# A change to a kernel

A Trainium2 kernel in raw Bass. Each change is traced through the code before it is run; then its result is given, and at the end why.

## The inputs

From the reference program:

~~~python
D_MODEL = 1024
BATCH = 1
SEQ = 512
DEPTH = 1
DEC_BATCH = 8
DEC_SEQ = 4
PAST_LEN = 2048
PAGE_SIZE = 128
HEAD_DIM = 64
HEADS_PER_GROUP = 8
DIL_GROUPS = ((128, 1), (512, 4), (2048, 16))
N_DIL = len(DIL_GROUPS)
N_ATTN_HEADS = N_DIL * HEADS_PER_GROUP
ATTN_WIDTH = N_ATTN_HEADS * HEAD_DIM
ATTN_OUT = HEADS_PER_GROUP * HEAD_DIM
ROT_DIM = HEAD_DIM // 4
ROPE_THETA = 500000.0
QUERY_BLOCK = 128
CONV_WIDTH = D_MODEL
CONV_K = 3
N_EXPERT_GROUPS = 4
EXPERTS_PER_GROUP = 4
TOP_K_IN_GROUP = 2
D_EXPERT = 512
RMS_EPS = 1e-6
IN_COLS = 3 * CONV_WIDTH + 3 * ATTN_WIDTH + 2 * D_MODEL
kernel_name = 'hybrid_conv_dilattn_hmoe_step'
~~~

The reference program's inputs, by name, type and shape:

~~~text
x_prompt: float32 [1, 512, 1024]
x_sample: float32 [8, 4, 1024]
cache_k1: float32 [1, 8, 128, 8, 64]
cache_v1: float32 [1, 8, 128, 8, 64]
cache_k2: float32 [1, 8, 512, 8, 64]
cache_v2: float32 [1, 8, 512, 8, 64]
cache_k3: float32 [1, 8, 2048, 8, 64]
cache_v3: float32 [1, 8, 2048, 8, 64]
state_conv: float32 [1, 8, 2, 1024]
c_prompt: float32 [1, 1024]
c_sample: float32 [8, 1024]
norm1_g: float32 [1, 1024]
norm2_g: float32 [1, 1024]
normf_g: float32 [1024]
w_ada: float32 [1, 1024, 6144]
b_ada: float32 [1, 6144]
w_in: float32 [1, 1024, 9728]
conv_w: float32 [1, 3, 1024]
w_conv_out: float32 [1, 1024, 1024]
w_attn_out: float32 [1, 512, 1024]
w_o: float32 [1, 1024, 1024]
w_rg: float32 [1, 1024, 4]
b_rg: float32 [1, 4]
w_re: float32 [1, 1024, 16]
b_re: float32 [1, 16]
w1: float32 [1, 4, 4, 1024, 512]
w3: float32 [1, 4, 4, 1024, 512]
w2: float32 [1, 4, 4, 512, 1024]
~~~

## The kernel

This version passes the check below. Parts that the changes do not touch are left out, as marked.

~~~python
from contextlib import ExitStack
import concourse.bass as bass
from concourse import mybir
F32 = mybir.dt.float32
F32R = mybir.dt.float32r
BF16 = mybir.dt.bfloat16
U16 = mybir.dt.uint16
I32 = mybir.dt.int32
ALU = mybir.AluOpType
ACT = mybir.ActivationFunctionType
AX = mybir.AxisListType
P = 128
D = 1024
KC = D // P
SEQ = 512
DEC_B, DEC_T = 8, 4
NS = DEC_B * DEC_T
NT = SEQ + NS
HALF = NT // 2
TILES = SEQ // P
# ... lines 21 to 23 left out
AC = HEADS * HD // P
# ... lines 25 to 28 left out
NE, DE = 16, 512
FC = DE // P
TS = 96
TG = TS // 32
DQ = D // 4
# ... lines 34 to 44 stand in the diff
COL_Q = 3 * D
COL_GC = COL_Q + 3 * GROUPS * AC * P
COL_GA = COL_GC + D
# ... lines 48 to 54 left out
RING = 4
# ... lines 56 to 71 left out
def _build(nc, x_prompt, x_sample, cache_k1, cache_v1, cache_k2, cache_v2, cache_k3, cache_v3,
           state_conv, c_prompt, c_sample, norm1_g, norm2_g, normf_g, w_ada, b_ada, w_in, conv_w,
           w_conv_out, w_attn_out, w_o, w_rg, b_rg, w_re, b_re, w1, w3, w2,
           k_ident, k_tri, k_small, k_ropec, k_ropes, k_maskp, k_masks,
           y_prompt, y_sample, k1_p, v1_p, k2_p, v2_p, k3_p, v3_p, conv_p,
           k1_s, v1_s, k2_s, v2_s, k3_s, v3_s, conv_s):
    caches = ((cache_k1, cache_v1), (cache_k2, cache_v2), (cache_k3, cache_v3))
# ... lines 79 to 85 stand in the diff
        def __init__(self, at):
            self.at = at
        def __call__(self, name, shape, dt=F32):
            n = 2 if dt in (BF16, U16) else 4
            for s in shape[1:]:
                n *= s
            t = nc.alloc_sbuf_tensor_at(name, shape, dt, offset=self.at)
            self.at += -(-n // 32) * 32
            assert self.at <= top, (name, self.at, top)
            return t
# ... lines 96 to 108 left out
    rstd = keep("rstd", [P, 8])
# ... lines 110 to 176 left out
    assert sample_end <= rope_at
    ltok = Region(pTs_at)("ltok", [2 + 2 * DEC_B, D])
    r = Region(kTs_at)
    pTs1 = r("pTs1", [P, 9, P])
    pTn1 = r("pTn1", [GROUPS * NS, P])
    pTs, pTn = (pTs0, pTs1), (pTn0, pTn1)
# ... lines 183 to 189 stand in the diff
    mixLo = r("mixLo", [P, KC, NT], F32R)
    x2_at = r.at
    oHi = r("oHi", [P, AC, NT], F32R)
    oLo = r("oLo", [P, AC, NT], F32R)
    assert r.at >= x2_at + TILES * D * 4
# ... lines 195 to 198 left out
    r = Region(x2_at)
# ... lines 200 to 202 left out
    h2_at = r.at
# ... lines 204 to 213 left out
    cst = r("cst", [P, 96])
# ... lines 215 to 217 left out
    slotf = r("slotf", [P, 2, 5])
    sloti = r("sloti", [P, 2, 5], I32)
    cw = r("cw", [P, 2, 5])
    shx = r("shx", [P, P + NS])
# ... lines 222 to 228 stand in the diff
    rs1 = r("rs1", [P, 12, 5])
    onehot = r("onehot", [P, 4, 5, NE])
    chosen = r("chosen", [P, 5, NE], BF16)
# ... lines 232 to 239 stand in the diff
    e2_0 = r("e2_0", [P, FC, D])
    xa = Region(r.at)("xa", [P, TILES + 1, D])
    xs = r("xs", [P, 2, KC, TS])
    sil = r("sil", [P, TG, P])
    hid = r("hid", [P, TG, P])
    hT = r("hT", [P, FC, TS])
    yq = r("yq", [P, TG, DQ])
    gate4 = r("gate4", [P, DQ])
    assert r.at <= oT_at + 3 * KC * DE * 4 + (TILES + 1) * D * 4
    r.at = oT_at + 3 * KC * DE * 4 + (TILES + 1) * D * 4
    e13_1 = r("e13_1", [P, 2, KC, DE])
# ... lines 251 to 257 stand in the diff
    e13 = (e13_0, e13_1)
    e1, e3 = ([w[:, n] for w in e13] for n in range(2))
    r = Region(base + P * 4)
    gwq = Region(r.at)("gwq", [P, TG, DQ])
    gw = r("gw", [TS, D])
    diag = Region(r.at)("diag", [P, 2, P])
    place = r("place", [TS, NT])
    slotq = r("slotq", [P, 2, 5])
    mine = r("mine", [P, TG])
    chose = r("chose", [P, TG])
    xgl = r("xgl", [TS, HEAD])
# ... lines 269 to 274 left out
    fq = r("fq", [P, TG, 2])
    assert r.at <= oT_at - 64
    r = Region(h2T_at)
    xaT = r("xaT", [P, KC, NT])
    lgr = r("lgr", [P, NT])
    iota = r("iota", [P, TS])
# ... lines 281 to 286 stand in the diff
    accs = r("accs", [NS, 2, D])
    junk3 = r("junk3", [P, D])
    normf = r("normf", [P, D])
    assert r.at <= oT_at + 2 * size
# ... lines 291 to 304 left out
    w1_v = w1[0].rearrange("g e (p t) f -> (g e) p (t f)", t=XT)
    w3_v = w3[0].rearrange("g e (p t) f -> (g e) p (t f)", t=XT)
# ... lines 307 to 311 left out
    ys_v = y_sample.rearrange("b q d -> (b q) d")
    def ada_source(nb, j):
# ... lines 314 to 322 stand in the diff
            g, kv = divmod(j, 3)
            col = COL_Q + GROUPS * AC * P * kv + AC * P * g + P * c
            return win[:, :, col:col + P]
        if m < C0:
            f, j = divmod(m - A0, 3)
            return win[:, :, D * j + P * f:D * j + P * f + P]
        assert m >= D0
        return wo[:, :, P * (m - D0):P * (m - D0) + P]
    def branch_source(j, cols):
# ... lines 332 to 339 left out
    SHIFTS = []
    for g in (2, 1):
# ... lines 342 to 344 left out
        for b in range(DEC_B):
            for kv in range(1 if g == 2 else 2):
                for i in range(parts):
                    src = caches[g][kv][0, b, DEC_T + i * n:DEC_T + (i + 1) * n].rearrange("r h d -> (r h d)")
                    dst = sample_kv[g][kv][0, b, i * n:(i + 1) * n].rearrange("r h d -> (r h d)")
                    SHIFTS.append((dst.rearrange("(x y) -> x y", x=64), src.rearrange("(x y) -> x y", x=64)))
    for kv in range(2):
        src = caches[0][kv][0, :, DEC_T:].rearrange("b r h d -> b (r h d)")
# ... lines 353 to 355 left out
    ZERO_AT = list(range(RING, RING + 36, 4))
    ZERO_N = len(ZERO_AT)
# ... lines 358 to 388 left out
    def kind(m):
# ... lines 390 to 392 left out
    def unit_at(G, slot):
        c, r_ = divmod(G - SLOTS_B, SLOTS_B)
        a, s = divmod(r_, UNIT_SLOTS)
# ... lines 396 to 403 stand in the diff
        cst_in = sem("cst_in")
# ... lines 405 to 483 left out
        late_in = sem("late_in")
# ... lines 485 to 494 left out
        h2_done = sem("h2_done")
        xa_done = sem("xa_done")
        xaT_pe = sem("xaT_pe")
        h2_act = sem("h2_act")
# ... lines 499 to 510 left out
        tab_done = sem("tab_done")
        zrow_done = sem("zrow_done")
# ... lines 513 to 520 stand in the diff
        hT_done = sem("hT_done")
        a_pe = sem("a_pe")
# ... lines 523 to 531 left out
        weigh_done = sem("weigh_done")
# ... lines 533 to 558 left out
        def _(sp):
# ... lines 560 to 599 left out
            for m in range(RING, C0):
# ... lines 601 to 613 left out
                if m < SHIFTS_AB + RING:
                    dst, src = SHIFTS[m - RING]
                    sp.dma_start(dst, src).then_inc(shift_out, 16)
                if m in ZERO_AT:
                    if m == ZERO_AT[0]:
                        sp.wait_ge(zrow_done, 1)
                    n0, n1 = (XTILES * (ZERO_AT.index(m) + n) // ZERO_N for n in range(2))
# ... lines 621 to 626 stand in the diff
                sp.dma_start(dst, src).then_inc(raw_in[m % RING], 16)
                cache_units(m)
            def shift_v3(b, j):
                n = (WINDOWS[2] - DEC_T) // 4
                src = cache_v3[0, b, DEC_T + j * n:DEC_T + (j + 1) * n].rearrange("b r h d -> (b r h d)")
                dst = v3_s[0, b, j * n:(j + 1) * n].rearrange("b r h d -> (b r h d)")
                sp.dma_start(dst.rearrange("(x y) -> x y", x=64), src.rearrange("(x y) -> x y", x=64))\
                    .then_inc(shift_out, 16)
            with sp.Fori(0, KC - 1) as f:
                for j in range(RING):
                    shift_v3(bass.ds(f, 1), j)
                    sp.wait_ge(lo_done, 4 * f + (C0 + j + 1))
                    src, dst = branch_source(j, bass.ds(f * P + P, P))
                    sp.dma_start(dst, src).then_inc(raw_in[j], 16)
            for m in range(D0, N_P):
# ... lines 642 to 648 left out
                if m == D0 + RING + 1:
                    sp.wait_ge(g_lo, 2 * KC)
                    sp.wait_ge(prow_out, 48)
                    sp.dma_start(tokt[:, :, :], mod_rows[0:1].to_broadcast([P, 3, D])).then_inc(rows_in, 16)
                    sp.dma_start(toks[:, :, :], mod_rows[1:9].unsqueeze(1).to_broadcast([DEC_B, DEC_T, 3, D]))\
                        .then_inc(rows_in, 16)
                if m == N_P - 2:
# ... lines 656 to 659 left out
                    sp.dma_start(wr[:, :, 0:4], w_rg[0].rearrange("(k p) n -> p k n", p=P)).then_inc(late_in, 16)
                    sp.dma_start(wr[:, :, 4:20], w_re[0].rearrange("(k p) n -> p k n", p=P)).then_inc(late_in, 16)
            sp.dma_start(tri[:, :], k_tri).then_inc(late_in, 16)
# ... lines 663 to 677 stand in the diff
            pairs = sp.value_load(tab[0:1, TABLE:TABLE + 1], min_val=NE // 2, max_val=MAX_PAIRS)
            before_last = sp.value_load(tab[0:1, TABLE + 1:TABLE + 2], min_val=NE // 2 - 1, max_val=MAX_PAIRS - 1)
# ... lines 680 to 703 stand in the diff
            for i, tt in enumerate(LAST_ORDER[1:] + LAST_ORDER[:1]):
                sp.wait_ge(f_y, i + 1)
# ... lines 706 to 716 left out
        def _(pe):
# ... lines 718 to 766 left out
            def project(m, slot, xhi, xlo, t, k_n=KC, free=None, fresh=False, mixed=False):
                if free is not None:
                    pe.wait_ge(bank_free[t], free)
                cols = slice(HALF * t, HALF * t + HALF)
# ... lines 771 to 779 left out
            def keys_values_T(G):
# ... lines 781 to 784 left out
                if kind(m) == "k":
# ... lines 786 to 788 left out
                    src = kT[:, c % 2, g, :]
                else:
# ... lines 791 to 793 left out
                    src = vf[:, :]
                for a in range(TILES):
                    mm = pe.transpose(psum[:, BANK_KV, P * a:P * a + P], src[:, P * a:P * a + P], ident[:, :])
                mm.then_inc(kt_pe if kind(m) == "k" else vt_pe, 1)
# ... lines 798 to 800 left out
                pe.transpose(psum[:, BANK_MISC, 0:P], src[:, at:at + P], ident[:, :]).then_inc(kn_pe, 1)
            def attend(G):
# ... lines 803 to 825 left out
                if u:
# ... lines 827 to 830 left out
                    for i in range(6):
                        g, tile_ = (0, i) if i < TILES else (i - TILES + 1, a)
# ... lines 833 to 969 left out
            def rows_shift(f):
                if f == 5:
                    pe.wait_ge(late_in, 96)
# ... lines 973 to 1021 left out
            router(1, 3, 0, slice(0, SEQ)).then_inc(lr_pe, 1)
            pe.wait_ge(xaT_dve, 3)
            router(0, 4, 256, slice(SEQ, NT))
            router(1, 4, 256, slice(SEQ, NT)).then_inc(lr_pe, 1)
# ... lines 1026 to 1035 left out
            for i in range(2):
                for c in range(2):
                    cols = slice(512 * c, 512 * c + 512)
# ... lines 1039 to 1055 left out
            pe.wait_ge(h2_act, 1)
            fill(1)
            pe.wait_ge(slot_done, 1)
            pe.wait_ge(h2_act, 2)
            for i, tt in enumerate(PICK_ORDER):
                n = P if tt < TILES else NS
                if i == TILES:
                    pe.wait_ge(tab_done, 1)
                    pairs = pe.value_load(tab[0:1, TABLE:TABLE + 1], min_val=NE // 2, max_val=MAX_PAIRS)
                    before_last = pe.value_load(tab[0:1, TABLE + 1:TABLE + 2], min_val=NE // 2 - 1, max_val=MAX_PAIRS - 1)
                if i >= 2:
                    pe.wait_ge(h2_done, i - 1)
# ... lines 1068 to 1074 stand in the diff
            pe.sem_inc(ye_pe, 3)
            def inner(jp, q, g):
                pe.wait_ge(xs_done, 6 * jp + (3 * q + g + 1))
                for k in range(KC):
                    for n in range(4):
                        mm = pe.matmul(psum[32 * n:32 * n + 32, g, 0:2 * P].rearrange("p (w f) -> p w f", w=2),
                                       xs[:, q, k, 32 * g:32 * g + 32], e13[q][:, :, k, P * n:P * n + P],
                                       start=(k == 0), stop=(k == KC - 1))
                mm.then_inc(a_pe, 1)
            def outer(jp, q, g):
                pe.wait_ge(hT_done, 6 * jp + (3 * q + g + 1))
                pe.wait_ge(ye_ev, 6 * jp + (3 * q + g + 1))
                for fc in range(FC):
                    for n in range(4):
                        mm = pe.matmul(psum[32 * n:32 * n + 32, 3 + g, 0:DQ], hT[:, fc, 32 * g:32 * g + 32],
# ... lines 1090 to 1097 stand in the diff
                if last:
                    pe.wait_ge(hT_done, 6 * jp + (3 * q + 3))
# ... lines 1100 to 1105 left out
                for g in range(TG):
# ... lines 1107 to 1112 left out
            pe.wait_ge(weigh_done, 8 * pairs)
            pe.wait_ge(ye_ev, 6 * pairs + 2)
            for i, tt in enumerate(LAST_ORDER):
# ... lines 1116 to 1120 left out
                for c in range(2):
                    cols = slice(512 * c, 512 * c + 512)
# ... lines 1123 to 1128 left out
        def _(act):
# ... lines 1130 to 1144 left out
            act.activation(rstd[:, :], stat[:, :], ACT.Sqrt).then_inc(sqrt_done, 1)
            act.wait_ge(rec_done, 1)
            def x_columns(tt):
                n = P if tt < TILES else NS
                act.wait_ge(xT_pe, tt + 1)
                act.activation(xT[:, 4:8, P * tt:P * tt + n],
                               psum[:, 2 * (tt % 2) + 1, :].rearrange("p (k n) -> p k n", n=P)[:, :, 0:n],
                               ACT.Copy).then_inc(xT_ev[1], 1)
            for tt in range(TILES + 1):
                n = P if tt < TILES else NS
                act.activation(xt[0:n, tt, :], xt[0:n, tt, :], ACT.Copy, scale=rstd[0:n, tt:tt + 1]).then_inc(xn_done, 1)
# ... lines 1156 to 1158 left out
            def split_hi(m, slot, count, pe_groups):
# ... lines 1160 to 1162 left out
                act.activation(whi[:, slot], wraw[:, slot], ACT.Copy).then_inc(hi_done, 1)
            def split_hi_at(m):
                split_hi(m, m % RING, 16 * (m // RING + 1), 2 * (m - RING + 1) if m >= RING else None)
            for half in range(2):
# ... lines 1167 to 1169 left out
                for k in range(4 * half, 4 * half + 4):
                    act.activation(hHi[:, k, 0:SEQ], xT[:, k, 0:SEQ], ACT.Identity,
                                   bias=modT[:, k, 0:1], scale=A1[:, k, 0:1]).then_inc(hhi_done, 1)
                    if k == 4 * half:
                        act.wait_ge(hsam_done, half + 1)
                        act.activation(hHi[:, k:k + 4, SEQ:NT], hraw[:, k:k + 4, SEQ:NT], ACT.Copy).then_inc(hhi_done, 1)
# ... lines 1176 to 1179 left out
            def decode(i):
# ... lines 1181 to 1183 left out
                if what == "K":
                    act.wait_ge(ktr_pe, 2 * x + 1)
                    act.activation(kTs[:, 0:8 * P], turned[:, 0:8 * P], ACT.Copy).then_inc(ktr_act, 1)
# ... lines 1187 to 1195 left out
            for G in range(2 * C0):
                m, t = divmod(G, 2)
                decode(G - DEC_G0)
                if G == ROWS_G + 1:
                    act.wait_ge(prow_pe, 1)
                    act.activation(prow[:, :, :], psum[0:9 * KC, BANK_MISC, 0:3 * P].rearrange("p (i n) -> p i n", n=P),
                                   ACT.Copy).then_inc(prow_ev, 1)
                if t == 0:
                    if m + LEAD < C0:
                        split_hi_at(m + LEAD)
                    if 2 <= m < B_P + 2 and kind(m - 2) == "v":
# ... lines 1207 to 1212 left out
                        act.activation(Vt[:, c % 2, :, g, :], psum[:, BANK_KV, :].rearrange("p (a n) -> p a n", n=P),
                                       ACT.Copy).then_inc(vt_ev, 1)
                u = unit_at(G, 2)
                if u:
# ... lines 1217 to 1219 left out
                    act.activation(pT[:, 0, :], score[0][:, 0:KEYS_P], ACT.Copy).then_inc(pt_act, 1)
# ... lines 1221 to 1226 left out
                if kind(m) == "b":
# ... lines 1228 to 1231 left out
                    act.activation(gb[:, t, :], psum[:, t, 0:HALF], ACT.Copy).then_inc(bank_free[t], 1)
                if kind(m) in "qkvu":
# ... lines 1234 to 1248 left out
                    act.activation(dst, psum[:, t, 0:HALF], ACT.Copy).then_inc(bank_free[t], 1)
# ... lines 1250 to 1252 left out
            for n in range(KC):
                act.activation(ybHi[:, n, :], yb[:, n, :], ACT.Copy).then_inc(yo_hi, 1)
# ... lines 1255 to 1257 left out
            for n in range(2):
                act.activation(ltok[:, 512 * n:512 * n + 512], psum[0:18, 6 + n, :], ACT.Copy).then_inc(lt_ev, 1)
            act.wait_ge(so_ev, 4)
            act.wait_ge(new_out, 16 * GROUPS * (AC + 1))
            act.activation(oHi[:, :, :], oT[:, :, :], ACT.Copy).then_inc(yo_hi, 1)
            with act.Fori(0, KC) as f:
                for j in range(RING):
                    split_hi(None, (j + LEAD) % RING, 16 * f + 16 * ((C0 + j + LEAD) // RING + 1), 8 * f + 2 * (C0 + j))
                    for t in range(2):
# ... lines 1267 to 1271 left out
                        act.activation((gsg if j % 2 else gyc)[:, t, :], psum[:, t, 0:HALF],
                                       ACT.Sigmoid if j % 2 else ACT.Copy).then_inc(bank_free[t], 1)
            split_hi_at(D0 + LEAD)
            def channels(k):
                act.wait_ge(xaT_pe, k + 1)
                act.activation(xaT[:, k, 0:SEQ], psum[:, XA_BANK[k], :], ACT.Copy).then_inc(xaT_act, 1)
            for f in range(KC):
                if D0 + LEAD + 1 + f < N_P:
                    split_hi_at(D0 + LEAD + 1 + f)
                if f == KC - 1:
                    act.activation(rstd[:, TILES + 1:8], stat[:, TILES + 1:8], ACT.Sqrt).then_inc(sqrt_done, 1)
# ... lines 1283 to 1295 left out
            act.activation(rstd[:, :], stat[:, :], ACT.Sqrt).then_inc(sqrt_done, 1)
            act.wait_ge(lr_pe, 1)
            act.activation(lgr[:, 0:SEQ], psum[:, 3, :], ACT.Copy).then_inc(moved_act, 1)
            act.wait_ge(lr_pe, 2)
            act.activation(lgr[:, SEQ:NT], psum[:, 4, 256:256 + NS], ACT.Copy).then_inc(moved_act, 1)
            act.wait_ge(rec_done, 2)
            for i in range(2):
                act.activation(diag[:, i, :], ident[:, :], ACT.Copy, scale=rstd[:, 2 + i:3 + i]).then_inc(xn_done, 1)
            for i in range(2):
                act.wait_ge(rt_dve, i + 1)
                if i == 0:
                    act.activation(rt[:, 1], rt[:, 0], ACT.Exp).then_inc(rt_act, 1)
                else:
# ... lines 1309 to 1315 stand in the diff
            before_last = act.value_load(tab[0:1, TABLE + 1:TABLE + 2], min_val=NE // 2 - 1, max_val=MAX_PAIRS - 1)
            def tile(jp, q, last=False):
                for g in range(TG):
                    act.wait_ge(a_pe, 6 * jp + (3 * q + g + 4))
                    act.activation(sil[:, g, :], psum[:, g, 0:P], ACT.Silu).then_inc(sil_done, 1)
                if last:
                    act.wait_ge(weigh_done, 8 * jp + (4 * q + 3))
# ... lines 1323 to 1326 left out
                act.wait_ge(weigh_done, 8 * jp + (4 * q + 5))
# ... lines 1328 to 1341 left out
            act.activation(rstd[:, TILES + 1:8], stat[:, TILES + 1:8], ACT.Sqrt).then_inc(sqrt_done, 1)
# ... lines 1343 to 1356 left out
        def _(dve):
            local = [0]
            def own(ins):
                local[0] += 1
                ins.then_inc(dve_local, 1)
                dve.wait_ge(dve_local, local[0])
# ... lines 1363 to 1390 left out
            def modulate(half):
# ... lines 1392 to 1400 left out
                src = xT[:, ks, SEQ:NT].rearrange("p k (b q) -> p k b q", q=DEC_T)
# ... lines 1402 to 1417 left out
            dve.tensor_scalar(stat[:, :], stat[:, :], 1.0 / D, EPS, ALU.mult, ALU.add).then_inc(ms_done, 1)
            dve.wait_ge(sqrt_done, 1)
            dve.reciprocal(rstd[:, :], rstd[:, :]).then_inc(rec_done, 1)
# ... lines 1421 to 1502 left out
            def decode(i):
# ... lines 1504 to 1514 left out
                if w is not None:
                    half, _, g, rp = kv_units[w]
                    n = 256 if g else P + GROUPS * NS
                    cols = slice(P * TILE0[g, rp], P * TILE0[g, rp] + n)
# ... lines 1519 to 1534 left out
                if what == "O":
                    dve.wait_ge(so_pe, x + 1)
                    for hh in range(2):
                        part = slice(HD * hh, HD * hh + HD)
                        src = psum[part, 4, 0:P].rearrange("p (k j n) -> p k j n", k=AC, j=4)[:, :, :, 4 * hh:4 * hh + 4]
                        dst = oT[part, :, SEQ + 16 * x:SEQ + 16 * x + 16].rearrange("p k (j q) -> p k j q", q=DEC_T)
                        dve.tensor_copy(dst, src).then_inc(so_ev, 1)
            SWAP = [i + 8 if i < 8 else i - 8 if i < 16 else i for i in range(32)]
            for G in range(2 * C0):
# ... lines 1544 to 1616 left out
                elif kind(m) == "c":
                    f = (m - A0) // 3
                    cols = slice(HALF * t, HALF * t + HALF)
# ... lines 1620 to 1628 left out
                elif kind(m) == "b":
                    f = (m - A0) // 3
                    conv(f, 1 + t)
                    for n in range(2) if t == 1 else ():
                        cols = slice(HALF * n, HALF * n + HALF)
                        dve.wait_ge(bank_free[n], m + 1)
                        dve.tensor_tensor(yb[:, f, cols], gb[:, n, :], yv[:, cols], ALU.mult).then_inc(yb_done, 1)
# ... lines 1636 to 1646 left out
            dve.sem_inc(g_m1, 2)
            dve.sem_inc(g_m2, 2)
            with dve.Fori(0, KC) as f:
                for j in range(RING):
                    split_lo((j + LEAD) % RING, 4 * f + (C0 + j + LEAD + 1))
                    for t in range(2):
# ... lines 1653 to 1655 left out
                        if j == 3:
                            cols = slice(HALF * t, HALF * t + HALF)
# ... lines 1658 to 1669 left out
            def residual(f):
# ... lines 1671 to 1675 left out
                cols = slice(P * f, P * f + P)
# ... lines 1677 to 1680 left out
            def scaled(f):
                cols = slice(P * f, P * f + P)
# ... lines 1683 to 1689 left out
            for m in range(D0, N_P):
# ... lines 1691 to 1715 left out
                dve.sem_inc(op_done, 1)
                if f == 5:
                    dve.wait_ge(shw_pe, 1)
                    dve.tensor_copy(shx[:, 0:P], psum[:, 7, 0:1].to_broadcast([P, P])).then_inc(shw_ev, 1)
                    dve.tensor_copy(shx[:, P:P + NS].rearrange("p (b q) -> p b q", q=DEC_T),
                                    psum[:, 7, 1:9].unsqueeze(2).to_broadcast([P, DEC_B, DEC_T])).then_inc(shw_ev, 1)
                if f == 6:
                    dve.wait_ge(late_in, 96)
# ... lines 1724 to 1735 left out
            last = slice(P * (KC - 1), P * KC)
            for tt in range(3, TILES + 1):
                n = P if tt < TILES else NS
                own(dve.tensor_tensor_reduce(out=sqj[0:n, tt, :], in0=x2[0:n, tt, last], in1=x2[0:n, tt, last], scale=1.0,
                                             scalar=0.0, op0=ALU.mult, op1=ALU.add, accum_out=sqp[0:n, tt, KC - 1:KC]))
            own(dve.tensor_reduce(stat[:, 0:TILES + 1], sqp[:, :, :], AX.X, ALU.add))
# ... lines 1742 to 1749 stand in the diff
                                  cst[:, 80:80 + NE].unsqueeze(1).to_broadcast([P, NE, NE]), ALU.is_ge))
            dve.wait_ge(sqrt_done, 3)
            dve.reciprocal(rstd[:, :], rstd[:, :]).then_inc(rec_done, 1)
            dve.wait_ge(rec_done, 2)
# ... lines 1754 to 1761 stand in the diff
                                  rstd[:, 0:TILES].unsqueeze(2).to_broadcast([P, TILES, 20]), ALU.mult))
            own(dve.tensor_tensor(lg[:, 0:TILES, :], lg[:, 0:TILES, :],
                                  brb[:, 0].unsqueeze(1).to_broadcast([P, TILES, 20]), ALU.add))
            own(dve.scalar_tensor_tensor(lg[0:NS, TILES, :], psum[0:NS, 2, 32 * TILES:32 * TILES + 20],
                                         rstd[0:NS, TILES:TILES + 1], brb[0:NS, 1], ALU.mult, ALU.add))
            tok4 = [P, 5, 4]
            rev = cst[:, 0:4].unsqueeze(1).to_broadcast(tok4)
# ... lines 1769 to 1776 left out
            dve.sem_inc(rt_dve, 1)
# ... lines 1778 to 1786 left out
            dve.sem_inc(rt_dve, 1)
# ... lines 1788 to 1802 left out
            dve.wait_ge(late_in, 112)
# ... lines 1804 to 1817 left out
            own(dve.tensor_tensor(ends[:, 5], ends[:, 5], cst[:, 64:64 + NE], ALU.add))
            own(dve.scalar_tensor_tensor(onehot[:, 3], before, float(TS), ends[:, 5].unsqueeze(1).to_broadcast([P, 5, NE]),
                                         ALU.is_ge, ALU.mult))
            own(dve.tensor_tensor(onehot[:, 3], onehot[:, 3], cst[:, 80:80 + NE].unsqueeze(1).to_broadcast([P, 5, NE]),
                                  ALU.add))
            own(dve.scalar_tensor_tensor(onehot[:, 3], onehot[:, 3], float(TS), before, ALU.mult, ALU.add))
            for r_ in range(2):
                own(dve.tensor_tensor(onehot[:, r_], onehot[:, r_], onehot[:, 3], ALU.mult))
# ... lines 1826 to 1835 stand in the diff
                                  cst[:, 16:16 + more], ALU.is_gt))
            own(dve.tensor_reduce(ntile[:, 7:8], ntile[:, 0:more], AX.X, ALU.add))
            own(dve.tensor_scalar(ntile[:, 7:8], ntile[:, 7:8], float(NE // 2), None, ALU.add))
            own(dve.tensor_copy(tab[:, TABLE:TABLE + 1], ntile[0:1, 7:8]))
            own(dve.tensor_scalar(tab[:, TABLE + 1:TABLE + 2], ntile[0:1, 7:8], -1.0, None, ALU.add))
            dve.sem_inc(tab_done, 1)
            normed(TILES)
            shape = [1, TABLE, NE]
            own(dve.tensor_tensor(cmpt[:, :, :], ends[0:1, 4].unsqueeze(1).to_broadcast(shape),
                                  cst[0:1, 32:32 + TABLE].unsqueeze(2).to_broadcast(shape), ALU.is_le))
            def channels_of(rows_):
                return rows_.rearrange("p (i t) -> p t i", t=XT)
            for g in range(TG):
                dve.wait_ge(xgT_pe, g + 1)
                dve.transpose(xs[:, 0, :, 32 * g:32 * g + 32], channels_of(psum[:, 5 + g, 0:DQ])).then_inc(xs_done, 1)
# ... lines 1851 to 1854 left out
            dve.sem_inc(tab_done, 1)
# ... lines 1856 to 1863 left out
            own(dve.tensor_scalar(zs, slots, -1.0, float(ZROW), ALU.mult, ALU.add))
# ... lines 1865 to 1867 left out
            own(dve.tensor_tensor(mine_l[:, :], cst[0:TS, 24:25], ntile[0:TS, 6:7], ALU.add))
            dve.tensor_copy(slotg[:, :, :], slotz[:, :, :]).then_inc(tab_done, 1)
            before_last = dve.value_load(tab[0:1, TABLE + 1:TABLE + 2], min_val=NE // 2 - 1, max_val=MAX_PAIRS - 1)
# ... lines 1871 to 1885 stand in the diff
                    dve.tensor_tensor(chose_l[:, :], mine_l[:, :], xgl[:, 5:6], ALU.is_equal).then_inc(weigh_done, 1)
                    dve.wait_ge(weigh_done, 8 * jp + (4 * q + 2))
                    dve.scalar_tensor_tensor(factor[:, :], xgl[:, 2:4], chose_l[:, 0:1], xgl[:, 0:2], ALU.mult, ALU.add)\
# ... lines 1889 to 1897 stand in the diff
                    dve.wait_ge(a_pe, 6 * jp + (3 * q + g + 4))
                    dve.tensor_tensor(hid[:, g, :], sil[:, g, :], psum[:, g, P:2 * P], ALU.mult).then_inc(hid_done, 1)
# ... lines 1900 to 1902 left out
                       .then_inc(hT_done, 1)
                gated(0)
# ... lines 1905 to 1918 stand in the diff
                    dve.wait_ge(yg_in[TILES], 32)
                    own(dve.tensor_tensor(accs[:, 0], accs[:, 0], accs[:, 1], ALU.add))
                    dve.wait_ge(g_done, 6 * jp + (3 * q + 1))
                    for n in range(2):
                        cols = slice(512 * n, 512 * n + 512)
                        dve.wait_ge(ye_pe, 6 * jp + (3 * q + n + 4))
                        dve.tensor_tensor(yev[:, cols], psum[0:TS, 6 + n, :], gw[:, cols], ALU.mult).then_inc(ye_ev, 1)
# ... lines 1926 to 1931 stand in the diff
                    dve.wait_ge(ye_pe, 6 * jp + (3 * q + g + 4))
                    dve.tensor_tensor(yq[:, g, :], psum[:, 3 + g, 0:DQ], gwq[:, g, :], ALU.mult).then_inc(ye_ev, 1)
            with dve.Fori(0, before_last) as jp:
                for q in range(2):
                    tile(jp, q)
            tile(before_last, 0)
            tile(before_last, 1, last=True)
            dve.wait_ge(late_in, 160)
# ... lines 1940 to 1962 left out
        def _(pool):
            pool.memset(zrow[:, :], 0.0).then_inc(zrow_done, 1)
# ... lines 1965 to 1975 left out
            for G in range(2 * B_P + 8):
                m, t = divmod(G, 2)
                if m < B_P and kind(m) in "qk":
                    R = 4 * (m // 3) + 2 * (m % 3) + t
                    cols = slice(HALF * t, HALF * t + HALF)
# ... lines 1981 to 1985 left out
                    pool.tensor_tensor(t1[:, t, :], rb[:, t, :], ropec[:, cols], ALU.mult).then_inc(rot_done, 1)
# ... lines 1987 to 2023 left out
            for g in range(GROUPS):
                for kv, src in enumerate((kn_rows, vn_rows)):
                    dst = sample_kv[g][kv][0, :, WINDOWS[g] - DEC_T:].rearrange("b q h d -> b (q h d)")
                    pool.dma_start(dst, src[g].rearrange("(b q) n -> b (q n)", q=DEC_T)).then_inc(tail_out, 16)
            pool.wait_ge(lt_ev, 2)
# ... lines 2029 to 2035 stand in the diff
                    pool.wait_ge(xgT_pe, TG)
                for i, tt in enumerate(PICK_ORDER):
                    n = P if tt < TILES else NS
# ... lines 2039 to 2045 stand in the diff
            pool.sem_inc(zrow_done, 1)
            def fetch(dst, r_, tt, op):
                at = bass.IndirectOffsetOnAxis(slotg[0:P if tt < TILES else NS, r_, tt:tt + 1], 0)
                if op == ALU.add and r_ == 1:
                    pool.wait_ge(yg_in[tt], 16)
                pool.indirect_dma_start(dst, None, y_rows, at, compute_op=op).then_inc(yg_in[tt], 16)
# ... lines 2052 to 2104 left out
        own = (new // DEC_T)[None, :] == 4 * half + j[:, None]
# ... lines 2106 to 2140 left out
~~~

## The check

Each version is built for the chip and then run in the instruction-level simulator with its race detector on. The run must end, and the outputs must be finite and agree with the reference within bounds. A version can fail by a data race, a semaphore race, a deadlock, NaN or inf, wrong values, a read of memory that it has not written, or a refusal by the build. The simulator fills memory that was never written with NaN and refuses most reads of bytes that still belong to an earlier tile.

## Change 1, to the kernel above

~~~diff
--- before.py
+++ after.py
@@ -34,11 +34,10 @@
 XT = 8
 MAX_TILES = NE + (2 * NT) // TS
 MAX_PAIRS = (MAX_TILES + 1) // 2
-XTILES = 2 * MAX_PAIRS + 1
-ZROW = XTILES * TS - 1
+XTILES = 2 * MAX_PAIRS
+ZROW = XTILES * TS
 HEAD = 8
-QROW = HEAD + DQ
-ROW = 4 * QROW
+ROW = D + P
 TABLE = 32
 PICK_ORDER = (2, 3, 0, 1, TILES)
 COUNT_STEPS = -(-NT // TS) - 1
@@ -79,7 +78,7 @@
     prompt_kv = ((k1_p, v1_p), (k2_p, v2_p), (k3_p, v3_p))
     sample_kv = ((k1_s, v1_s), (k2_s, v2_s), (k3_s, v3_s))
     x_rows = nc.dram_tensor("x_rows", [XTILES * TS, ROW], F32, kind="Internal").ap()
-    y_rows = x_rows.rearrange("r c -> (r c)")[0:XTILES * TS * D].rearrange("(r d) -> r d", d=D)
+    y_rows = nc.dram_tensor("y_rows", [XTILES * TS + 1, D], F32, kind="Internal").ap()
     base = -(-nc.sbuf_base // 64) * 64
     top = nc.sbuf_top
     class Region:
@@ -183,7 +182,7 @@
     toks_at = top - KC * NT * 4
     toks_at -= toks_at % 32
     assert sample_end <= toks_at
-    zrow = Region(top - 2048 - 64)("zrow", [P, ROW // 2])
+    zrow = Region(top - 2048 - 256)("zrow", [P, ROW // 2])
     ybHi = Region(toks_at)("ybHi", [P, KC, NT], F32R)
     ybLo = Region(yb_at)("ybLo", [P, KC, NT], F32R)
     r = Region(c_region)
@@ -222,7 +221,7 @@
     brb = r("brb", [P, 2, 20])
     tab = r("tab", [1, TABLE + 4], I32)
     r = Region(h2_at)
-    h2 = r("h2", [P, TILES + 1, 4, QROW])
+    h2 = r("h2", [P, TILES + 1, ROW])
     lg_at = r.at
     lg = r("lg", [P, 5, 20])
     rt = r("rt", [P, 14, 5, 4])
@@ -232,8 +231,6 @@
     cmp6 = r("cmp6", [P, NE, COUNT_STEPS])
     ends = r("ends", [P, 7, NE])
     upto = Region(r.at)("upto", [P, NE, NE])
-    cmpt = r("cmpt", [1, TABLE, NE])
-    eidf = r("eidf", [1, TABLE + 16])
     assert r.at <= toks_at
     r = Region(oT_at)
     e13_0 = r("e13_0", [P, 2, KC, DE])
@@ -251,7 +248,10 @@
     h2T_at = r.at
     e2_1 = r("e2_1", [P, FC, D])
     assert r.at <= h2T_at + KC * NT * 4
-    xg = Region(h2_at)("xg", [P, 2, TG, QROW])
+    r = Region(h2_at)
+    xg = r("xg", [P, 2, TG, DQ])
+    heads = r("heads", [P, 2, TG, HEAD])
+    assert r.at <= lg_at
     yev = Region(tokt_at)("yev", [TS, D])
     e2 = (e2_0, e2_1)
     size = KC * DE * 4
@@ -281,6 +281,8 @@
     first = r("first", [P, TILES + 1, TS])
     lowest = r("lowest", [P, TILES + 1])
     counted = r("counted", [P, 96])
+    cmpt = r("cmpt", [1, TABLE, NE])
+    eidf = r("eidf", [1, TABLE + 16])
     assert r.at <= x2_at
     r = Region(oT_at)
     ya = r("ya", [P, 2, 2, D])
@@ -314,9 +316,10 @@
         return wada[:, 2 * j:2 * j + 2, BLOCK * nb:BLOCK * nb + BLOCK]
     def lines(w):
         return w[:, :, :].rearrange("p t f -> p (t f)")
-    def x_source(tile_, r_, cols=slice(0, QROW)):
-        rows_ = x_rows[tile_].rearrange("(g n) c -> n g c", g=TG)
-        return rows_[:, :, QROW * r_ + cols.start:QROW * r_ + cols.stop]
+    def x_source(tile_, r_):
+        return x_rows[tile_].rearrange("(g n) c -> n g c", g=TG)[:, :, DQ * r_:DQ * r_ + DQ]
+    def head_source(tile_):
+        return x_rows[tile_].rearrange("(g n) c -> n g c", g=TG)[:, :, D:D + HEAD]
     def piece_source(m):
         if m < A0:
             c, j = divmod(m, 9)
@@ -396,8 +399,6 @@
         if s != slot or not 0 <= c < AC or a >= TILES:
             return None
         return c * UNITS + a, c, a
-    def quarters(src):
-        return src.rearrange("p (r c) -> p r c", r=4)
     with ExitStack() as ctx:
         def sem(name):
             return ctx.enter_context(nc.semaphore(name))
@@ -513,8 +514,8 @@
         xz_out = sem("xz_out")
         disp_out = sem("disp_out")
         xg_in = [sem("xg_in0"), sem("xg_in1")]
-        e1_in = [sem("e1_in0"), sem("e1_in1")]
-        e3_in = [sem("e3_in0"), sem("e3_in1")]
+        heads_in = [sem("heads_in0"), sem("heads_in1")]
+        e13_in = [sem("e13_in0"), sem("e13_in1")]
         e2_in = [sem("e2_in0"), sem("e2_in1")]
         xgT_pe = sem("xgT_pe")
         xs_done = sem("xs_done")
@@ -621,6 +622,9 @@
                     zdst = x_rows[TS * n0:TS * n1].rearrange("(p r) (o n) -> p (r o) n", p=TS, o=2)
                     zsrc = zrow[0:TS, :].rearrange("p (o n) -> p o n", o=1)
                     sp.dma_start(zdst, zsrc.to_broadcast([TS, 2 * (n1 - n0), ROW // 2])).then_inc(xz_out, 16)
+                    if m == ZERO_AT[0]:
+                        sp.dma_start(y_rows[ZROW:ZROW + 1].rearrange("r (o n) -> (r o) n", o=2), zrow[0:2, 0:D // 2])\
+                            .then_inc(xz_out, 16)
             for m in range(C0, C0 + RING):
                 sp.wait_ge(lo_done, m - RING + 1)
                 src, dst = branch_source(m - C0, slice(0, P))
@@ -663,15 +667,15 @@
             sp.dma_start(cst[:, :], k_small[:, 0:96]).then_inc(late_in, 16)
             sp.dma_start(br[:, 0:4], b_rg.to_broadcast([P, 4])).then_inc(late_in, 16)
             sp.dma_start(br[:, 4:20], b_re.to_broadcast([P, 16])).then_inc(late_in, 16)
-            sp.dma_start(lines(e1[0]), w1_v[0]).then_inc(e1_in[0], 16)
-            sp.dma_start(lines(e3[0]), w3_v[0]).then_inc(e3_in[0], 16)
+            sp.dma_start(lines(e1[0]), w1_v[0]).then_inc(e13_in[0], 16)
+            sp.dma_start(lines(e3[0]), w3_v[0]).then_inc(e13_in[0], 16)
             sp.dma_start(lines(e2[0]), w2_v[0]).then_inc(e2_in[0], 16)
             for j in range(RING):
                 shift_v3(slice(KC - 1, KC), j)
             sp.wait_ge(grp, 2 * N_P)
             sp.dma_start(iota[:, :], k_small[:, 96:96 + TS]).then_inc(late_in, 16)
-            sp.dma_start(lines(e1[1]), w1_v[1]).then_inc(e1_in[1], 16)
-            sp.dma_start(lines(e3[1]), w3_v[1]).then_inc(e3_in[1], 16)
+            sp.dma_start(lines(e1[1]), w1_v[1]).then_inc(e13_in[1], 16)
+            sp.dma_start(lines(e3[1]), w3_v[1]).then_inc(e13_in[1], 16)
             sp.wait_ge(lr_pe, 2)
             sp.dma_start(lines(e2[1]), w2_v[1]).then_inc(e2_in[1], 16)
             sp.wait_ge(tab_done, 2)
@@ -680,24 +684,25 @@
             sp.wait_ge(xgT_pe, TG)
             sp.wait_ge(disp_out, 160)
             for r_ in range(4):
-                sp.dma_start(xg[32 * r_:32 * r_ + 32, 0, :, 0:HEAD], x_source(slice(0, TS), r_, slice(0, HEAD)))\
-                    .then_inc(xg_in[0], 16)
-            for r_ in range(4):
                 sp.dma_start(xg[32 * r_:32 * r_ + 32, 1], x_source(slice(TS, 2 * TS), r_)).then_inc(xg_in[1], 16)
-            sp.dma_start(xgl[:, :], x_rows[bass.ds((2 * before_last + 1) * TS, TS), 0:HEAD]).then_inc(late_in, 16)
-            sp.dma_start(place[:, :], k_small[0:TS, 96 + TS:96 + TS + NT]).then_inc(late_in, 16)
             with sp.Fori(1, pairs) as jp:
                 for q in range(2):
                     e = sp.value_load(tab[0:1, bass.ds(2 * jp + q, 1)], min_val=0, max_val=NE - 1)
-                    sp.wait_ge(weigh_done, 8 * jp + (4 * q - 3))
+                    sp.wait_ge(xs_done, 6 * jp + (3 * q - 3))
                     for r_ in range(4):
                         sp.dma_start(xg[32 * r_:32 * r_ + 32, q], x_source(bass.ds((2 * jp + q) * TS, TS), r_))\
                             .then_inc(xg_in[q], 16)
                     sp.wait_ge(a_pe, 6 * jp + 3 * q)
-                    sp.dma_start(lines(e1[q]), w1_v[bass.ds(e, 1)].rearrange("e p f -> (e p) f")).then_inc(e1_in[q], 16)
-                    sp.dma_start(lines(e3[q]), w3_v[bass.ds(e, 1)].rearrange("e p f -> (e p) f")).then_inc(e3_in[q], 16)
+                    sp.dma_start(lines(e1[q]), w1_v[bass.ds(e, 1)].rearrange("e p f -> (e p) f")).then_inc(e13_in[q], 16)
+                    sp.dma_start(lines(e3[q]), w3_v[bass.ds(e, 1)].rearrange("e p f -> (e p) f")).then_inc(e13_in[q], 16)
+                    sp.wait_ge(weigh_done, 8 * jp + (4 * q - 3))
+                    sp.dma_start(heads[:, q].rearrange("(r n) g c -> r n g c", r=4),
+                                 head_source(bass.ds((2 * jp + q) * TS, TS)).unsqueeze(0).to_broadcast([4, 32, TG, HEAD]))\
+                        .then_inc(heads_in[q], 16)
                     sp.wait_ge(ye_pe, 6 * jp + 3 * q)
                     sp.dma_start(lines(e2[q]), w2_v[bass.ds(e, 1)].rearrange("e p f -> (e p) f")).then_inc(e2_in[q], 16)
+            sp.dma_start(xgl[:, :], x_rows[bass.ds((2 * before_last + 1) * TS, TS), D:D + HEAD]).then_inc(late_in, 16)
+            sp.dma_start(place[:, :], k_small[0:TS, 96 + TS:96 + TS + NT]).then_inc(late_in, 16)
             sp.wait_ge(a_pe, 6 * pairs)
             sp.wait_ge(late_in, 144)
             sp.dma_start(normf[:, :], normf_g.rearrange("(a n) -> a n", a=1).to_broadcast([P, D])).then_inc(late_in, 16)
@@ -1068,7 +1073,7 @@
                 for g in range(TG):
                     for r_ in range(4):
                         mm = pe.matmul(psum[32 * r_:32 * r_ + 32, 5 + g, 0:DQ], first[0:n, tt, 32 * g:32 * g + 32],
-                                       h2[0:n, tt, r_, HEAD:QROW], start=(i == 0), stop=(i == TILES))
+                                       h2[0:n, tt, DQ * r_:DQ * r_ + DQ], start=(i == 0), stop=(i == TILES))
                     if i == TILES:
                         mm.then_inc(xgT_pe, 1)
             pe.sem_inc(a_pe, 3)
@@ -1090,8 +1095,7 @@
                                        e2[q][:, fc, DQ * n:DQ * n + DQ], start=(fc == 0), stop=(fc == FC - 1))
                 mm.then_inc(ye_pe, 1)
             def tile(jp, q, last=False):
-                pe.wait_ge(e1_in[q], 16 * jp + 16)
-                pe.wait_ge(e3_in[q], 16 * jp + 16)
+                pe.wait_ge(e13_in[q], 32 * jp + 32)
                 for g in range(TG):
                     inner(jp, q, g)
                 pe.wait_ge(e2_in[q], 16 * jp + 16)
@@ -1309,7 +1313,7 @@
                     act.activation(rs1[:, 0], rs1[:, 11], ACT.Exp).then_inc(rt_act, 1)
                 act.wait_ge(h2_pe, i + 1)
                 made = psum[:, 6 * i:6 * i + 2, :].rearrange("p b n -> p (b n)")
-                act.activation(h2[:, 2 + i, :, HEAD:QROW], quarters(made), ACT.Copy).then_inc(h2_act, 1)
+                act.activation(h2[:, 2 + i, 0:D], made, ACT.Copy).then_inc(h2_act, 1)
             act.sem_inc(ye_ev, 3)
             act.sem_inc(ye_out, 64)
             act.wait_ge(tab_done, 1)
@@ -1742,8 +1746,8 @@
             dve.tensor_scalar(stat[:, :], stat[:, :], 1.0 / D, EPS, ALU.mult, ALU.add).then_inc(ms_done, 1)
             own(dve.memset(ones_b[:, :], 1.0))
             own(dve.memset(lg[:, :, :], 0.0))
-            own(dve.memset(h2[:, :, :, 0:HEAD], 0.0))
-            own(dve.tensor_copy(h2[:, :, :, 4], cst[:, 24:24 + TILES + 1].unsqueeze(2).to_broadcast([P, TILES + 1, 4])))
+            own(dve.memset(h2[:, :, D:ROW], 0.0))
+            own(dve.tensor_copy(h2[:, :, D + 4], cst[:, 24:24 + TILES + 1]))
             own(dve.tensor_copy(mine[:, :], cst[:, 29:29 + TG]))
             own(dve.tensor_copy(tri_b[:, :], tri[:, :]))
             own(dve.tensor_tensor(upto[:, :, :], cst[:, 80:80 + NE].unsqueeze(2).to_broadcast([P, NE, NE]),
@@ -1754,8 +1758,8 @@
             def normed(tt):
                 n = P if tt < TILES else NS
                 shift = (tokt if tt < TILES else toks)[0:n, 1, :]
-                dve.scalar_tensor_tensor(h2[0:n, tt, :, HEAD:QROW], quarters(xa[0:n, tt, :]), rstd[0:n, tt:tt + 1],
-                                         quarters(shift), ALU.mult, ALU.add).then_inc(h2_done, 1)
+                dve.scalar_tensor_tensor(h2[0:n, tt, 0:D], xa[0:n, tt, :], rstd[0:n, tt:tt + 1], shift, ALU.mult, ALU.add)\
+                    .then_inc(h2_done, 1)
             dve.wait_ge(lg_pe, 1)
             own(dve.tensor_tensor(lg[:, 0:TILES, :],
                                   psum[:, 2, 0:32 * TILES].rearrange("p (t n) -> p t n", n=32)[:, :, 0:20],
@@ -1826,10 +1830,9 @@
             own(dve.tensor_reduce(slotf[:, :, :], onehot[:, 0:2], AX.X, ALU.add))
             own(dve.tensor_copy(sloti[:, :, :], slotf[:, :, :]))
             dve.sem_inc(slot_done, 1)
-            for r_ in range(2):
-                own(dve.tensor_copy(h2[:, 0:TILES, :, 2 * r_], cw[:, r_, 0:TILES].unsqueeze(2).to_broadcast([P, TILES, 4])))
-                own(dve.tensor_copy(h2[0:NS, TILES, :, 2 * r_ + 1], cw[0:NS, r_, TILES:TILES + 1].to_broadcast([NS, 4])))
-            dve.tensor_copy(h2[:, :, :, 5], slotf[:, 0].unsqueeze(2).to_broadcast([P, TILES + 1, 4])).then_inc(weigh_done, 1)
+            own(dve.tensor_copy(h2[:, 0:TILES, D:D + 4:2], cw[:, :, 0:TILES].rearrange("p r t -> p t r")))
+            own(dve.tensor_copy(h2[0:NS, TILES, D + 1:D + 4:2], cw[0:NS, :, TILES]))
+            dve.tensor_copy(h2[:, :, D + 5], slotf[:, 0]).then_inc(weigh_done, 1)
             normed(1)
             more = MAX_PAIRS - NE // 2
             own(dve.tensor_tensor(ntile[:, 0:more], ends[:, 4, NE - 1:NE].to_broadcast([P, more]),
@@ -1871,15 +1874,15 @@
             def tile(jp, q, last=False):
                 nx = 1 - q
                 def chosen_weights():
-                    dve.wait_ge(xg_in[q], 64 * jp + 64)
+                    dve.wait_ge(heads_in[q], 16 * jp + 16)
                     dve.wait_ge(weigh_done, 8 * jp + (4 * q + 1))
-                    dve.tensor_tensor(chose[:, :], mine[:, :], xg[:, q, :, 5], ALU.is_equal).then_inc(weigh_done, 1)
+                    dve.tensor_tensor(chose[:, :], mine[:, :], heads[:, q, :, 5], ALU.is_equal).then_inc(weigh_done, 1)
                     dve.tensor_scalar(mine[:, :], mine[:, :], float(TS), None, ALU.add).then_inc(weigh_done, 1)
                     dve.wait_ge(weigh_done, 8 * jp + (4 * q + 3))
-                    dve.tensor_tensor(fq[:, :, :], xg[:, q, :, 2:4], chose[:, :].unsqueeze(2).to_broadcast([P, TG, 2]),
+                    dve.tensor_tensor(fq[:, :, :], heads[:, q, :, 2:4], chose[:, :].unsqueeze(2).to_broadcast([P, TG, 2]),
                                       ALU.mult).then_inc(weigh_done, 1)
                     dve.wait_ge(weigh_done, 8 * jp + (4 * q + 4))
-                    dve.tensor_tensor(fq[:, :, :], fq[:, :, :], xg[:, q, :, 0:2], ALU.add).then_inc(weigh_done, 1)
+                    dve.tensor_tensor(fq[:, :, :], fq[:, :, :], heads[:, q, :, 0:2], ALU.add).then_inc(weigh_done, 1)
                 def chosen_last():
                     dve.wait_ge(late_in, 144)
                     dve.wait_ge(weigh_done, 8 * jp + (4 * q + 1))
@@ -1889,9 +1892,9 @@
                        .then_inc(weigh_done, 1)
                     dve.tensor_scalar(place[:, :], place[:, :], xgl[:, 4:5], None, ALU.is_equal).then_inc(weigh_done, 1)
                 def next_rows():
-                    dve.wait_ge(xg_in[nx], 64 * jp + (64 * q + 64))
+                    dve.wait_ge(xg_in[nx], 64 * jp + 64)
                     for g in range(TG):
-                        dve.transpose(xs[:, nx, :, 32 * g:32 * g + 32], channels_of(xg[:, nx, g, HEAD:QROW]))\
+                        dve.transpose(xs[:, nx, :, 32 * g:32 * g + 32], channels_of(xg[:, nx, g, :]))\
                            .then_inc(xs_done, 1)
                 def gated(g):
                     dve.wait_ge(sil_done, 6 * jp + (3 * q + g + 1))
@@ -1905,14 +1908,10 @@
                 turned_hidden(0)
                 gated(1)
                 turned_hidden(1)
-                if last:
-                    chosen_last()
-                else:
-                    chosen_weights()
-                    next_rows()
                 gated(2)
                 turned_hidden(2)
                 if last:
+                    chosen_last()
                     dve.wait_ge(yg_in[0], 32)
                     for r_ in range(2):
                         own(dve.tensor_tensor(x2[:, 0, :], x2[:, 0, :], ya[:, 0, r_], ALU.add))
@@ -1926,6 +1925,8 @@
                     own(dve.tensor_tensor(accs[:, 0], accs[:, 0], toks[:, 2, :], ALU.mult))
                     own(dve.tensor_tensor(x2[0:NS, TILES, :], x2[0:NS, TILES, :], accs[:, 0], ALU.add))
                     return
+                next_rows()
+                chosen_weights()
                 dve.wait_ge(ye_out, 128 * jp + (64 * q + 64))
                 for g in range(TG):
                     dve.wait_ge(g_done, 6 * jp + (3 * q + g + 1))
@@ -2029,7 +2030,7 @@
             pool.dma_start(conv_p[0, 0], ltok[0:2, :]).then_inc(conv_out, 16)
             pool.dma_start(conv_s[0].rearrange("b r c -> (b r) c"), ltok[2:18, :]).then_inc(conv_out, 16)
             pool.wait_ge(conv_out, 32)
-            pool.wait_ge(xz_out, 16 * ZERO_N)
+            pool.wait_ge(xz_out, 16 * (ZERO_N + 1))
             pool.wait_ge(slot_done, 2)
             for r_ in range(2):
                 if r_ == 1:
@@ -2039,7 +2040,15 @@
                     pool.wait_ge(weigh_done, 1)
                     pool.wait_ge(*((h2_act, i + 1) if i < 2 else (h2_done, i - 1)))
                     pool.indirect_dma_start(x_rows, bass.IndirectOffsetOnAxis(sloti[0:n, r_, tt:tt + 1], 0),
-                                            h2[0:n, tt].rearrange("p r c -> p (r c)"), None).then_inc(disp_out, 16)
+                                            h2[0:n, tt], None).then_inc(disp_out, 16)
+            pool.wait_ge(disp_out, 160)
+            for q in range(2):
+                pool.dma_start(heads[:, q].rearrange("(r n) g c -> r n g c", r=4),
+                               head_source(slice(TS * q, TS * q + TS)).unsqueeze(0).to_broadcast([4, 32, TG, HEAD]))\
+                    .then_inc(disp_out, 16)
+            pool.wait_ge(disp_out, 192)
+            for q in range(2):
+                pool.sem_inc(heads_in[q], 16)
             pool.wait_ge(tab_done, 3)
             pairs = pool.value_load(tab[0:1, TABLE:TABLE + 1], min_val=NE // 2, max_val=MAX_PAIRS)
             pool.wait_ge(ye_out, 128 * pairs)
~~~

### Trace

1. Hunks in order.
- Constants: XTILES, ZROW and ROW change, and QROW goes.
- `y_rows` becomes its own DRAM tensor.
- `zrow` starts at top - 2304.
- `h2` becomes [P, 5, ROW].
- `cmpt` and `eidf` move to the `h2T_at` region.
- `xg` shrinks and `heads` is new, both at `h2_at`.
- `x_source` changes, `head_source` is new, `quarters` is gone.
- `e1_in`/`e3_in` merge into `e13_in`; `heads_in` is new.
- One zero DMA to `y_rows` is added on `xz_out`.
- SP's expert loop is reordered; the `xgl` and `place` loads follow it.
- PE, ACT and DVE index `h2` flat.
- DVE's `tile` moves `chosen_last`, `chosen_weights` and `next_rows`.
- Pool waits for one more zero DMA and fills `heads` for tiles 0 and 1.

2. Sizes. MAX_TILES = 16 + 1088//96 = 27, MAX_PAIRS = 14, XTILES = 28, ZROW = 2688, ROW = 1152. `x_rows` has 2688 rows and `y_rows` 2689. The largest tile is 27, rows 2592 to 2687. Row 2688 exists only in `y_rows` and receives two runs of 512 floats from `zrow[0:2, 0:D // 2]`. The gather reads only `y_rows`, so the index is in range.

3. Zero fill. The nine x fills use `XTILES * i // 9`, from 0 to 28, and cover every row. `zrow` holds 576 floats, 2304 bytes, ending exactly at `top`. The new DMA follows the `zrow_done` wait. Pool's 16 * 10 = 160 matches ten increments.

4. Is `zrow` still being read when `ybHi` is written? `ybHi` starts at `toks_at` and its 17408 bytes reach over `zrow`. The ordering lies in the unprinted lines before ACT's `ybHi` loop. An unchanged wait for 144 on `xz_out` would not cover ten DMAs, but no such wait is printed. ACT must also have passed `raw_in` waits for pieces issued after m = 36, yet the Trainium skill ("DMA: Bandwidth & Descriptors") says completion is not FIFO per issuing engine, so that alone is no proof. Whether these waits cover the reads of `zrow` stays an open risk.

5. `h2` region. The old `h2` took 5 * 1056 * 4 = 21120 bytes and the new one 23040. `cmpt` (2048) and `eidf` (192) leave, so the asserted end falls by 320. `upto`, 1024 bytes at the end, was formerly covered by `cmpt` and is no longer under the assert. Its end is 704 bytes beyond the old asserted end. Whether that meets `toks` depends on `h2_at`, whose lines are left out. In the other region 2240 bytes are added under `assert r.at <= x2_at`. The total there cannot be formed.

6. `h2` columns. The memset covers 1024:1152. The copy to `D:D + 4:2` is [P, 4, 2] from `cw` turned to p t r. Columns 1024 and 1026 receive the two prompt weights, and 1025 and 1027 the sample ones. Column 1028 is the token number and 1029 `slotf[:, 0]`. These are the old header positions 0 to 5. `weigh_done` still becomes 1 before dispatch. ACT writes `h2[:, 2 + i, 0:D]` and `normed` the others, so each dispatched row is full.

7. Overwriting `h2`. Pool waits `xgT_pe` for TG before its second dispatch round, then `disp_out` 160 before filling `heads`. The PE reads and all ten scatter reads are therefore over. SP waits for the same two before writing `xg`. `xg` takes 6144 bytes and `heads` follows with 192, so they are disjoint.

8. `xg` counts. Tile 0 is transposed from PSUM, so `xg_in[0]` has no initial load. Tile 1 brings `xg_in[1]` to 64. For q = 0, jp = 0, tile 1 needs 64. For q = 1, jp = 0, tile 2 is the first load on `xg_in[0]` and needs 64. At jp = 5, q = 1, tile 12 is the sixth load and needs 384 = 64 * 5 + 64. The changed formula is right.
SP loads tile t after `xs_done` reaches 3t - 3, and t - 1 tiles' transposes give 3(t - 1), which covers tile t - 2.

9. `heads_in` counts. Pool waits 192 on `disp_out`, then adds 16 to each. Could SP's next DMA meet the first wait of 16? It waits `weigh_done` 8jp + 4q - 3, which is 5 for tile 2, and DVE reaches 5 only after its wait on `heads_in[0]`. Tile 3 needs 9, after tile 1's wait. Closed, and the same wait protects the reads of the old `heads[q]`.

10. The `heads` destination is `"(r n) g c -> r n g c"`. Its dim 0 steps 32 partitions and dim 1 one partition. The Trainium skill ("DMA: Bandwidth & Descriptors", rules) says an SBUF-side DMA pattern with a non-leading partition step mis-addresses. Taken literally, on a chip most partitions would keep old `h2` bytes and the gates would be finite but wrong.
Here r and n are adjacent and in order: four steps of 32 with 32 steps of one are exactly one run of 128 partitions, unlike that rule's `(k p)` example, which swaps them. The two sides may also differ in shape, since the `toks` DMA pairs [NS, 3, D] with [8, 4, 3, D]. Whether the destination is folded to 128 is builder behaviour not visible here, so the step leaves a risk. The source broadcast over r gives each 32-partition block the same three headers, as `mine` by g requires.

11. Weights. `e13_in[q]` rises by 32 per pair and PE waits 32jp + 32. The next two DMAs wait `a_pe` 6jp + 3q, which follows PE's earlier wait, so neither can fill the previous count. That `a_pe` value, with 3 preset, means t - 1 tiles are done and buffer q is free.

12. Could SP's order deadlock? Before tile t's `heads` and e2 loads SP waits for tile t - 2's `weigh_done` and then `ye_pe`. Tile t - 2 needs `xg` of t - 1, already issued, its own `heads`, already issued, and its own weights. No cycle. SP's last `ye_pe` wait is 6 * pairs - 3, met by tile 2 * pairs - 3, before the last tile.

13. Tail. `xgl` and `place` now load after the loop, and `late_in` still reads 112, 144, 160 in order. `place` overlays `diag`, last read in the fill phase. `chosen_last` comes after `turned_hidden(2)`; ACT issues all three Silus before its `weigh_done` wait, so `gated(2)` is not blocked. Starting at 8jp + 5, the three increments reach 8 * pairs. `chosen_weights` after `next_rows` adds four, and ACT's wait of 8jp + 4q + 5 is met before DVE waits on `g_done`.

14. Weighing. Every printed count, index and bound closes. The riskiest new access is the `heads` DMA; its ordering is closed by `pool.wait_ge(disp_out, 160)` and `sp.wait_ge(weigh_done, 8 * jp + (4 * q - 3))`, while its partition pattern is sound only if folded to one run of 128. The tenth read of `zrow` and the end of `upto` depend on lines left out. The forecast is a narrow pass. If it fails, a race over `zrow` would be met first, then wrong gate values.

Verdict before the run: it passes the check (chance of passing: 57 in 100).

### Result

The version was refused by the build.

~~~text
AssertionError: Cannot rearrange SBTensorHandle or PSumTensorHandle across different partitions
  line 2147, in kernel: _build(nc, *args)
  line 559, in _build: @block.sync
  line 699, in _: sp.dma_start(heads[:, q].rearrange("(r n) g c -> r n g c", r=4),
~~~

## Trying a fix

Step 10 named this destination. The split `"(r n) g c -> r n g c"` of `heads[:, q]` at line 699 divides its 128 partitions, which the AssertionError refuses; Pool's fill repeats it. Separate 32-partition copies, as for `xg`, need 64 per tile on `heads_in[q]` and 160 + 128 on `disp_out`.

~~~diff
--- before.py
+++ after.py
@@ -697,7 +697,7 @@
                     sp.dma_start(lines(e3[q]), w3_v[bass.ds(e, 1)].rearrange("e p f -> (e p) f")).then_inc(e13_in[q], 16)
                     sp.wait_ge(weigh_done, 8 * jp + (4 * q - 3))
-                    sp.dma_start(heads[:, q].rearrange("(r n) g c -> r n g c", r=4),
-                                 head_source(bass.ds((2 * jp + q) * TS, TS)).unsqueeze(0).to_broadcast([4, 32, TG, HEAD]))\
-                        .then_inc(heads_in[q], 16)
+                    for r_ in range(4):
+                        sp.dma_start(heads[32 * r_:32 * r_ + 32, q], head_source(bass.ds((2 * jp + q) * TS, TS)))\
+                            .then_inc(heads_in[q], 16)
                     sp.wait_ge(ye_pe, 6 * jp + 3 * q)
                     sp.dma_start(lines(e2[q]), w2_v[bass.ds(e, 1)].rearrange("e p f -> (e p) f")).then_inc(e2_in[q], 16)
@@ -1875,5 +1875,5 @@
                 nx = 1 - q
                 def chosen_weights():
-                    dve.wait_ge(heads_in[q], 16 * jp + 16)
+                    dve.wait_ge(heads_in[q], 64 * jp + 64)
                     dve.wait_ge(weigh_done, 8 * jp + (4 * q + 1))
                     dve.tensor_tensor(chose[:, :], mine[:, :], heads[:, q, :, 5], ALU.is_equal).then_inc(weigh_done, 1)
@@ -2044,10 +2044,10 @@
             pool.wait_ge(disp_out, 160)
             for q in range(2):
-                pool.dma_start(heads[:, q].rearrange("(r n) g c -> r n g c", r=4),
-                               head_source(slice(TS * q, TS * q + TS)).unsqueeze(0).to_broadcast([4, 32, TG, HEAD]))\
-                    .then_inc(disp_out, 16)
-            pool.wait_ge(disp_out, 192)
+                for r_ in range(4):
+                    pool.dma_start(heads[32 * r_:32 * r_ + 32, q], head_source(slice(TS * q, TS * q + TS)))\
+                        .then_inc(disp_out, 16)
+            pool.wait_ge(disp_out, 288)
             for q in range(2):
-                pool.sem_inc(heads_in[q], 16)
+                pool.sem_inc(heads_in[q], 64)
             pool.wait_ge(tab_done, 3)
             pairs = pool.value_load(tab[0:1, TABLE:TABLE + 1], min_val=NE // 2, max_val=MAX_PAIRS)
~~~

Each copy now pairs [32, TG, HEAD] on both sides, the form the `xg` loads use, and no partition axis is split. Pool waits for eight fills, then adds 64; SP adds 64 per later tile, and the wait is 64 * jp + 64. Bytes stay the same. The tenth read of `zrow` and the unguarded end of `upto` rest on left-out lines and could now show as a race, so a pass is only moderately likely. Chance of passing: 66 in 100.

The patched version passed the check.

The patched version passed the check; it was not run on a chip. The run confirms the 32-partition slices and the counts 64 and 288 together, and no hunk was tested alone. The patch cures the fault in SP's loads and in Pool's fill, so no printed place is left to mend. It gives up the single broadcast DMA per tile, using four, while `heads` and the rest of the change stay.

## Why change 1 failed

The rule that decides the case comes from the build message: a `rearrange` view of an SBTensorHandle may not split its partition dimension, even where the pieces name one run in order. Before the change the headers came in with the `xg` rows, through four DMAs to plain slices. The DMA rules of the Trainium skill say of partition steps in a later dimension "Builds and runs but mis-addresses"; here the build refuses first.

On a chip. The build refuses this version, so no program exists and nothing reaches a chip.

The trace in hindsight. Step 10 quoted the right expression, then left the outcome open because r and n are adjacent. Adjacency shows which partitions are named, but not that the view is allowed.

The printed code gave a contrast: the `xg` loads place the same 32-partition blocks with four DMAs, `xg[32 * r_:32 * r_ + 32, q]`. The `toks` comparison did not help, because that destination is the plain `toks[:, :, :]` and only the DRAM source has the extra dimension.

Step 14 ranked a race over `zrow` first. An operand that the builder refuses is met while the program is built, before any race can be seen. The patched version keeps the tenth read of `zrow` from step 4 and the placement of `upto` from step 5, and it passed, so neither failed the check. The left-out lines that settle them are still not shown. The counts in steps 2, 3, 8, 9 and 11 to 13 hold for the version as traced; the patch replaces those of `heads_in` and of Pool's fill.

To carry over. Wherever a change takes a `rearrange` view of an SBUF or PSUM tensor, for instance to merge several DMAs to blocks of partitions into one, check whether the view splits the partition dimension. This builder refused such a view of an SBUF tensor even though the split covered one contiguous run in order, and its message names PSUM tensors as well.
